# A change to a kernel

A Trainium2 kernel in Tile for eight cores. Each change is traced through the code before it is run; then its result is given, and at the end why.

## The inputs

From the reference program:

~~~python
D_MODEL = 1024
BATCH = 1
SEQ = 1024
DEPTH = 2
N_META = 16
BLOCK = 128
MLA_HEADS = 4
Q_LORA = 256
KV_LORA = 256
QK_NOPE = 128
QK_ROPE = 64
QK_HEAD = QK_NOPE + QK_ROPE
V_HEAD = 128
MLA_WIDTH = MLA_HEADS * V_HEAD
RET_HEADS = 4
RET_HEAD = 128
RET_WIDTH = RET_HEADS * RET_HEAD
MIX_WIDTH = MLA_WIDTH + RET_WIDTH
IN_SIZES = (Q_LORA, KV_LORA, QK_ROPE, RET_WIDTH, RET_WIDTH, RET_WIDTH, RET_WIDTH)
N_IN = sum(IN_SIZES)
D_FF = -(-(8 * D_MODEL) // (3 * 256)) * 256
ROPE_BASE = 10000.0
EPS = 1e-6
NEG_INF = -1e30
kernel_name = "hybrid_mla_retention_swiglu"
_drawn_inputs = setup_float32
def setup_float32(seed: int = 0) -> dict:
    key = jax.random.key(0)
    ks = jax.random.split(key, 20)
    def w(k, shape, fan_in):
        return jax.random.normal(k, shape, jnp.float32) * fan_in ** -0.5
    def gain(k, shape):
        return 1.0 + 0.02 * jax.random.normal(k, shape, jnp.float32)
    return {
        "x": jax.random.normal(ks[0], (BATCH, SEQ, D_MODEL), jnp.float32),
        "meta_tokens": jax.random.normal(ks[1], (N_META, D_MODEL), jnp.float32),
        "attn_norm_g": gain(ks[2], (DEPTH, D_MODEL)),
        "w_in": w(ks[3], (DEPTH, D_MODEL, N_IN), D_MODEL),
        "q_a_norm_g": gain(ks[4], (DEPTH, Q_LORA)),
        "w_q_b": w(ks[5], (DEPTH, Q_LORA, MLA_HEADS * QK_HEAD), Q_LORA),
        "kv_a_norm_g": gain(ks[6], (DEPTH, KV_LORA)),
        "w_kv_b": w(ks[7], (DEPTH, KV_LORA, MLA_HEADS * (QK_NOPE + V_HEAD)), KV_LORA),
        "q_norm_g": gain(ks[8], (DEPTH, QK_HEAD)),
        "k_norm_g": gain(ks[9], (DEPTH, QK_HEAD)),
        "mla_out_norm_g": gain(ks[10], (DEPTH, MLA_WIDTH)),
        "ret_norm_g": gain(ks[11], (DEPTH, RET_WIDTH)),
        "ret_norm_b": 0.02 * jax.random.normal(ks[12], (DEPTH, RET_WIDTH), jnp.float32),
        "w_out": w(ks[13], (DEPTH, MIX_WIDTH, D_MODEL), MIX_WIDTH),
        "ffn_norm_g": gain(ks[14], (DEPTH, D_MODEL)),
        "w_gate_up": w(ks[15], (DEPTH, D_MODEL, 2 * D_FF), D_MODEL),
        "w_down": w(ks[16], (DEPTH, D_FF, D_MODEL), D_FF),
    }
def setup_float32(seed=0):
    import zlib
    import numpy as np
    out = dict(_drawn_inputs(seed))
    spreads = {}
    factors = {'q_a_norm_g': 4.605,
     'q_norm_g': 4.995,
     'k_norm_g': 4.458,
     'mla_out_norm_g': 3.331,
     'ret_norm_g': 6.061,
     'ret_norm_b': 5.621,
     'ffn_norm_g': 3.393}
    for name, (base, spread) in spreads.items():
        noise = np.random.default_rng([zlib.crc32(name.encode()), seed]).standard_normal(out[name].shape)
        drawn = base * np.exp(spread * noise) if base else spread * noise
        out[name] = __import__('jax').numpy.asarray(drawn.astype(out[name].dtype))
    for name, factor in factors.items():
        out[name] = (out[name] * factor).astype(out[name].dtype)
    return out
def setup_inputs():
    return {k: jnp.asarray(v).astype(jnp.bfloat16) for k, v in setup_float32(0).items()}
~~~

## The kernel

This version passes the check below. Parts that the changes do not touch are left out, as marked.

~~~python
import ml_dtypes
import numpy as np
import concourse.bass as bass
import concourse.tile as tile
from concourse import mybir
from concourse.replica_groups import get_hbm_peer
F32 = mybir.dt.float32
BF = mybir.dt.bfloat16
FH = mybir.dt.float16
ACT = mybir.ActivationFunctionType
ALU = mybir.AluOpType
AX = mybir.AxisListType
ALL = ("core_a", "core_b", "hbm")
GROUPS = [list(range(8))]
T = 130
EPS = 1e-6
NEG = -1e30
def input_shard_spec():
    return {"x": (None, ALL, None), "meta_tokens": (ALL, None)}
def host_tables():
    gam = 1.0 - 2.0 ** (-5.0 - np.arange(4, dtype=np.float64))
    lg = np.log(gam)
    idx = np.arange(128, dtype=np.float64)
    ks = 128.0 ** -0.5
    t = {}
    rope = np.zeros((8, 128, 4, T), np.float32)
    mask = np.zeros((8, 128, 1024), np.float32)
    coef = np.zeros((8, 128, 40), np.float32)
    mmask = np.full((8, 128, 64), NEG, np.float32)
    mdec = np.zeros((8, 128, 64), np.float32)
    def ang(dim, pos):
        inv = (10000.0 ** (-np.arange(0, dim, 2, dtype=np.float32) / np.float32(dim))).astype(np.float32)
        return (pos.astype(np.float32)[:, None] * inv[None, :]).astype(np.float32)
    for c in range(8):
        pos = np.concatenate([16 + 128 * c + np.arange(128), np.array([2 * c, 2 * c + 1])])
        am = ang(64, pos)
        ar = ang(128, pos)
        rope[c, :, 0] = np.tile(np.cos(am).T, (4, 1))
        rope[c, :, 1] = np.tile(np.sin(am).T, (4, 1))
        rope[c, :, 2] = np.tile(np.cos(ar).T, (2, 1))
        rope[c, :, 3] = np.tile(np.sin(ar).T, (2, 1))
        q = 128 * c + np.arange(128)
        mask[c] = np.where(q[:, None] >= np.arange(1024)[None], 0.0, NEG)
        j = c + 1
        coef[c, :, 32:40] = np.exp((15 - 2 * c - np.arange(2))[None, :] * lg[:, None]).reshape(1, 8) * ks
        for i in range(8):
            if i < j:
                coef[c, :, i * 4:i * 4 + 4] = np.exp(128.0 * lg * (j - 1 - i))[None]
        for h in range(4):
            for i in range(2):
                n = 2 * c + i
                mmask[c, h * 32 + 2:h * 32 + 32] = 0.0
                for k in range(n + 1):
                    mmask[c, h * 32 + i, h * 16 + k] = 0.0
                    mdec[c, h * 32 + i, h * 16 + k] = np.exp((n - 15) * lg[h])
    t["rope"] = rope.reshape(8 * 128, 4 * T)
    t["mask"] = mask.reshape(8 * 128, 1024).astype(ml_dtypes.bfloat16)
    zeta = np.stack([np.exp((127 - idx) * lg[h]) * ks for h in range(4)], 1)
    t["percore"] = np.concatenate([coef, mmask, mdec, np.broadcast_to(zeta[None], (8, 128, 4)).astype(np.float32)], 2).reshape(8 * 128, 172)
    d = idx[None, :] - idx[:, None]
    dec = np.stack([np.where(d >= 0, np.exp(np.maximum(d, 0) * lg[h]), 0.0) * ks for h in range(4)], 1)
    xi = np.broadcast_to(np.stack([np.exp((idx + 1) * lg[h]) for h in range(4)])[None], (128, 4, 128))
    reph = np.zeros((128, 4, 128))
    for h in range(4):
        for k in range(16):
            reph[k, h, h * 16 + k] = 1.0
    t["cst"] = np.concatenate([a.reshape(128, -1) for a in (dec, xi, reph)], 1).astype(np.float16)
    def rot(D, n):
        m = np.zeros((128, 128))
        for b in range(n):
            for i in range(D // 2):
                m[b * D + i, b * D + i + D // 2] = -1.0
                m[b * D + i + D // 2, b * D + i] = 1.0
        return m
    r64, r128 = rot(64, 2), rot(128, 1)
    dup = np.zeros((128, 128))
    for p in range(2):
        for i in range(64):
            dup[i, p * 64 + i] = 1.0
    rdup = np.zeros((128, 128))
    rdup[0:64] = (r64 @ dup.T)[:, 0:64].T
    t["mats"] = np.concatenate([np.eye(128), r64.T, r128.T, dup, rdup], 1).astype(np.float16)
    op = np.zeros((128, 2, 128))
    op[0:64, 0] = 1.0
    op[64:, 1] = 1.0
    t["ones"] = np.concatenate([np.full((128, 128), 1 / 1024.0), np.full((128, 128), 1 / 256.0), np.ones((128, 128)),
                                op.reshape(128, 256), np.eye(128)], 1).astype(ml_dtypes.bfloat16)
    return t
def kernel(tc, ins, outs):
    nc = tc.nc
    V, S, G, P, SY = nc.vector, nc.scalar, nc.gpsimd, nc.tensor, nc.sync
    tabs = {k: nc.inline_tensor(np.ascontiguousarray(v), name="tab_" + k) for k, v in host_tables().items()}
    out = outs[0]
    pid = G.partition_id()
    half = (SY.partition_id() % 2) * 1408
    from contextlib import ExitStack
    with ExitStack() as st:
        cp = st.enter_context(tc.sbuf_pool(name="cst", bufs=1))
        wp = st.enter_context(tc.sbuf_pool(name="wts", bufs=1))
        ap_ = st.enter_context(tc.sbuf_pool(name="act", bufs=1))
        pp = st.enter_context(tc.psum_pool(name="ps", bufs=1))
        def mm(shape=(128, 512), dt=F32, n=None):
            return pp.tile(list(shape), dt, name="mm", tag="mm", bufs=8)
        SH = {"kh16": ("x16", 2), "rv16": ("x16", 2), "qh16": ("x16", 2), "rk_": ("rn", 1), "rqn": ("rn", 1), "sqn": ("sqn", 1),
              "sqn2": ("sqn", 1), "xt": ("b2k", 2), "mt": ("b2k", 2), "sq": ("b2k", 2), "om": ("b2k", 2), "hT": ("hg", 1), "identf": ("ident", 1), "onm": ("onm", 1), "on": ("on", 4),
              "sS0": ("aa", 1), "sS1": ("hg", 1)}
        def act(name, shape, dt, bufs=1):
            tag, bufs = SH.get(name, (name, bufs))
            return ap_.tile(list(shape), dt, name=name, tag=tag, bufs=bufs)
        def bc(ap, shape):
            return ap.to_broadcast(list(shape))
        st.enter_context(tc.manual_schedule(engines={mybir.EngineType.PE, mybir.EngineType.Activation, mybir.EngineType.DVE, mybir.EngineType.SP, mybir.EngineType.Pool}))
        ones = cp.tile([128, 768], BF, name="ones")
        S.dma_start(out=ones[:], in_=tabs["ones"][:, :])
        xt = act("xt", [128, 1024], BF)
        SY.dma_start(out=xt[:], in_=ins["x"][0])
        dum = cp.tile([128, 512], BF, name="dum")
        V.memset(dum[:], 0.0)
        epsc = cp.tile([128, 2], F32, name="epsc")
        V.memset(epsc[:, 0:1], EPS)
        V.memset(epsc[:, 1:2], 192 * EPS)
        def warm(n):
            pw = mm([128, 512])
            for i in range(n):
                P.matmul(pw[:], dum[:, 0:128], dum[:], start=True, stop=True)
        ga1 = cp.tile([16, 128], BF, name="ga1")
        SY.dma_start(out=ga1[:], in_=ins["attn_norm_g"].rearrange("l (k p) -> (l k) p", p=128))
        mt = act("mt", [2, 1024], BF)
        S.dma_start(out=mt[:], in_=ins["meta_tokens"][:, :])
        S.preload_act_table_set("natural_log_exp_and_others")
        rope = cp.tile([128, 4, T], F32, name="rope")
        G.dma_start(out=rope[:].rearrange("p a t -> p (a t)"), in_=tabs["rope"][bass.ds(pid * 128, 128), :])
        ga2 = cp.tile([12, 256], BF, name="ga2")
        V.memset(ga2[:], 0.0)
        gb = cp.tile([40, 128], BF, name="gb")
        off = {"k_norm_g": 8, "q_norm_g": 10}
        S.dma_start(out=ga2[0:4, 0:128], in_=ins["kv_a_norm_g"].rearrange("l (k p) -> (l k) p", p=128))
        SY.dma_start(out=ga2[8:10, 0:192], in_=ins["k_norm_g"][:, :])
        mats = cp.tile([128, 640], FH, name="mats")
        S.dma_start(out=mats[:], in_=tabs["mats"][:, :])
        pc = cp.tile([128, 172], F32, name="pc")
        G.dma_start(out=pc[:], in_=tabs["percore"][bass.ds(pid * 128, 128), :])
        mask = cp.tile([128, 1024], BF, name="mask")
        G.dma_start(out=mask[:], in_=tabs["mask"][bass.ds(pid * 128, 128), :])
        S.dma_start(out=ga2[4:8, 0:128], in_=ins["q_a_norm_g"].rearrange("l (k p) -> (l k) p", p=128))
        S.dma_start(out=ga2[10:12, 0:192], in_=ins["q_norm_g"][:, :])
        cst = cp.tile([128, 1536], FH, name="cst")
        r = 0
        for n, k in (("mla_out_norm_g", 8), ("ret_norm_g", 8), ("ret_norm_b", 8), ("ffn_norm_g", 16)):
            G.dma_start(out=gb[r:r + k, :], in_=ins[n].rearrange("l (k p) -> (l k) p", p=128))
            off[n] = r
            r += k
        ident = mats[:, 0:128]
        r64T, r128T, dupT, rdupT = [mats[:, 128 * i:128 * i + 128] for i in range(1, 5)]
        o1024, o256, o1 = [ones[:, 128 * i:128 * i + 128] for i in range(3)]
        opar = [ones[:, 384 + 128 * i:512 + 128 * i] for i in range(2)]
        identb = ones[:, 640:768]
        dec = cst[:, 0:512]
        xi = cst[:, 512:1024]
        reph = cst[:, 1024:1536]
        mzeta, mmask, mdec, zeta = pc[:, 32:40], pc[:, 40:104], pc[:, 104:168], pc[:, 168:172]
        qrz = cp.tile([128, 4, T], FH, name="qrz")
        V.memset(qrz[:], 0.0)
        pmz2 = cp.tile([128, 2, 128], FH, name="pmz2")
        V.memset(pmz2[:], 0.0)
        qmz = cp.tile([128, 3, 4, 32], FH, name="qmz")
        V.memset(qmz[:], 0.0)
        sz = cp.tile([128, 2, 128], FH, name="sz")
        V.memset(sz[:], 0.0)
        mallv = cp.tile([128, 512], FH, name="mallv")
        G.memset(mallv[:], 0.0)
        diag = cp.tile([128, 32, 128], FH, name="diag")
        def gains(nm, g_, n, w_=1):
            gf = cp.tile([128, w_, n], F32, name=nm + "f")
            pg = mm([128, w_, n], BF)
            for i in range(w_):
                P.transpose(pg[:, i], g_[:, 128 * i:128 * i + 128], identb[0:n, 0:n])
            V.tensor_copy(out=gf[:], in_=pg[:])
            return gf[:].rearrange("p w n -> p (w n)")
        for c in range(8):
            G.tensor_tensor(diag[:, 4 * c:4 * c + 4, :], bc(mats[:, 0:128].unsqueeze(1), [128, 4, 128]),
                            bc(pc[:, 4 * c:4 * c + 4].unsqueeze(2), [128, 4, 128]), op=ALU.mult)
        h = cp.tile([128, 8, T], F32, name="h")
        warm(5)
        psm = mm([128, 8, 2], BF)
        pst = [mm([128, 4, 128], BF), mm([128, 4, 128], BF)]
        for k in range(8):
            P.transpose(pst[k // 4][:, k % 4, :], xt[:, k * 128:(k + 1) * 128], identb)
        for k in range(8):
            P.transpose(psm[:, k, :], mt[:, k * 128:(k + 1) * 128], identb[0:2, 0:2])
        V.tensor_copy(out=h[:, 0:4, 0:128], in_=pst[0][:])
        S.copy(h[:, 4:8, 0:128], pst[1][:])
        V.tensor_copy(out=h[:, :, 128:130], in_=psm[:])
        GN = gains("ga1", ga1, 16)
        def ring(name, shape, tag="ring", bufs=7):
            return wp.tile(list(shape), BF, name=name, tag=tag, bufs=bufs)
        queue = []
        def wdma(out, in_, after=None):
            d = SY.dma_start(out=out, in_=in_)
            queue.append(d)
            if after is not None:
                tc.add_manual_dep(d.ins, after.ins.name, mybir.DependencyInfo(mybir.DependencyClass.Sync, mybir.DependencyReason.DATA),
                                  reason="behind the exchange")
            if len(queue) > 3:
                tc.add_manual_dep(d.ins, queue[-4].ins.name, mybir.DependencyInfo(mybir.DependencyClass.Sync, mybir.DependencyReason.DATA),
                                  reason="bounded queue")
        def wload(l):
            w = {"late": [], "later": []}
            win = ins["w_in"][l].rearrange("(k p) n -> p k n", p=128)
            wa = wp.tile([128, 8, 576], BF, name="wa", tag="wa", bufs=1)
            wdma(wa[:, :, 256:576], win[:, :, 256:576])
            wkv = wp.tile([128, 2, 1024], BF, name="wkv", tag="wkv", bufs=1)
            wdma(wkv[:], ins["w_kv_b"][l].rearrange("(k p) n -> p k n", p=128))
            wdma(wa[:, :, 0:256], win[:, :, 0:256])
            wq = wp.tile([128, 2, 768], BF, name="wq", tag="wq", bufs=1)
# ... lines 216 to 219 left out
                def rload(k, after=None, t=t, i=i):
                    wdma(t[:, k:k + 4], win[:, k:k + 4, 576 + 512 * i:1088 + 512 * i], after)
# ... lines 222 to 283 left out
        def powm(o, i, eps):
            S.activation(o, i, ACT.Ln, bias=epsc[:, 0:1] if eps == EPS else epsc[:, 1:2])
            S.activation(o, o, ACT.Exp, scale=-0.5)
        GRP = ((0, 3), (3, 3), (6, 2))
        class Norm:
            def __init__(self, gain, TT):
                self.gain, self.TT = gain, TT
                self.hg = act("hg", [128, 8, T], F32)
                self.sq = act("sq", [128, 8, T], BF)
                self.ps = None
            def feed(self, a, n):
                S.activation(self.sq[:, a:a + n, 0:self.TT], h[:, a:a + n, 0:self.TT], ACT.Square)
            def sums(self, a, n):
                if self.ps is None:
                    self.ps = mm([128, T])
                for k in range(a, a + n):
                    P.matmul(self.ps[:, 0:self.TT], o1024, self.sq[:, k, 0:self.TT], start=k == 0, stop=k == 7)
            def scale(self, a, n, eng):
                eng.tensor_tensor(self.hg[:, a:a + n, 0:self.TT], h[:, a:a + n, 0:self.TT],
                                bc(self.gain[:, a:a + n].unsqueeze(2), [128, n, self.TT]), op=ALU.mult)
            def finish(self):
                TT = self.TT
                warm(4)
                hn = act("hn", [128, 8, T], FH)
                rs = act("rs", [128, T], F32)
                powm(rs[:, 0:TT], self.ps[:, 0:TT], EPS)
                for a, n in ((0, 1), (1, 1), (2, 2), (4, 2)):
                    V.tensor_tensor(hn[:, a:a + n, 0:TT], self.hg[:, a:a + n, 0:TT],
                                    bc(rs[:, 0:TT].unsqueeze(1), [128, n, TT]), op=ALU.mult)
                for k in (6, 7):
                    V.scalar_tensor_tensor(hn[:, k, 0:TT], h[:, k, 0:TT], self.gain[:, k:k + 1], rs[:, 0:TT], op0=ALU.mult, op1=ALU.mult)
                return hn
        def lin(ps, w, c0, n, src, t0, t1):
            for k in range(8):
                P.matmul(ps, w[:, k, c0:c0 + n], src[:, k, t0:t1], start=k == 0, stop=k == 7)
        def lin_k(outs, src, TT):
            for k in range(8):
                for ps, w, cols in outs:
                    for i, c, n in cols:
                        P.matmul(ps[0:n, i, 0:TT], w[:, k, c:c + n], src[:, k, 0:TT], start=k == 0 and i == 0, stop=k == 7 and i == 1)
# ... lines 324 to 332 left out
        for l in range(2):
            first = l == 0
            TQ = T if first else 128
            hn = na.finish()
            KT = wp.tile([128, 2, 8, 3, T], FH, name="KT", tag="kt", bufs=1)
            VA = wp.tile([128, 8, 512], FH, name="VA", tag="vu", bufs=2)
            UA = wp.tile([128, 8, 528], FH, name="UA", tag="vu", bufs=2)
            ko, qo = off["k_norm_g"], off["q_norm_g"]
            go, bo = off["ret_norm_g"] + 4 * l, off["ret_norm_b"] + 4 * l
            def two(t, j, TT):
                if isinstance(t, list):
                    return t[j][:, :, 0:TT]
                return t[:, j, 0:2 * T].rearrange("p (a t) -> p a t", a=2)[:, :, 0:TT]
            def linear(w_, nm_, TT, js, pb):
                for j in js:
                    for i in range(2):
                        lin(two(pb, j, TT)[:, i], w_[nm_], 256 * j + 128 * i, 128, hn, 0, TT)
# ... lines 350 to 375 left out
            if first:
                V.tensor_copy(out=ga2[:, 192:256], in_=ga2[:, 128:192])
                GA = gains("ga2", ga2, 12, 2)
# ... lines 379 to 423 left out
            def q_sum():
                for j in range(2):
                    psq = mm([128, 2, T])
                    for i in range(2):
                        P.matmul(psq[:, i, 0:TQ], o1, sqn2[:, 2 * j + i, 0:TQ], start=True, stop=False)
                        P.matmul(psq[:, i, 0:TQ], opar[i], sqr[:, j, 0:TQ], start=False, stop=True)
                    powm(rqn[:, 2 * j:2 * j + 2, 0:TQ], psq[:, :, 0:TQ], 192 * EPS)
            def q_rope():
                prt = mm([128, 2, T])
                for j in range(2):
                    P.matmul(prt[:, j, 0:TQ], r64T, qr16[:, j, 0:TQ], start=True, stop=True)
                t1 = act("t1", [128, 2, T], F32, bufs=2)
                t2 = act("t2", [128, 2, T], F32, bufs=2)
                V.tensor_tensor(t1[:, :, 0:TQ], qr16[:, :, 0:TQ], bc(rope[:, 0:1, 0:TQ], [128, 2, TQ]), op=ALU.mult)
                V.tensor_tensor(t2[:, :, 0:TQ], prt[:, :, 0:TQ], bc(rope[:, 1:2, 0:TQ], [128, 2, TQ]), op=ALU.mult)
                V.tensor_tensor(t1[:, :, 0:TQ], t1[:, :, 0:TQ], t2[:, :, 0:TQ], op=ALU.add)
                return t1
            def q_norm(j, t1):
                V.scalar_tensor_tensor(qn[:, 2 * j:2 * j + 2, 0:TQ], two(pq, j, TQ), GA[:, qo + l:qo + l + 1],
                                       rqn[:, 2 * j:2 * j + 2, 0:TQ], op0=ALU.mult, op1=ALU.mult)
                for p_ in range(2):
                    sl = slice(64 * p_, 64 * p_ + 64)
                    V.tensor_tensor(qrz[sl, 2 * j + p_, 0:TQ], t1[sl, j, 0:TQ], rqn[sl, 2 * j + p_, 0:TQ], op=ALU.mult)
# ... lines 447 to 477 left out
            S.copy(mvsend[:], pvm[:])
            with tc.collective(replica_groups=GROUPS, shared_outs=[KT[:], VA[:], mallv[:]], sems=4, stream="kv") as cc:
                inc = []
                for j in range(2):
                    inc.append(cc.remote_dma_broadcast_einops(KT[:, j].rearrange("p r a t -> p r (a t)"),
                                                              ksend[:, j].rearrange("p a t -> p (a t)"),
                                                              remote_sem=cc.sems[j], repeat="R p f -> S p R f"))
                i3 = cc.remote_dma_broadcast_einops(mallv[0:16, :], mvsend[:], remote_sem=cc.sems[3], repeat="R p f -> S (R p) f")
                inc.append(cc.remote_dma_broadcast_einops(VA[:], vsend[:], remote_sem=cc.sems[2], repeat="R p f -> S p R f"))
                for j in range(2):
                    cc.wait_inc(cc.sems[j], inc[j], acquire=[KT[:, j]])
                cc.wait_inc(cc.sems[3], i3, acquire=[mallv[:]])
                cc.wait_inc(cc.sems[2], inc[2], acquire=[VA[:]])
            for i, f in enumerate(w["late"]):
                f(klast if i == 1 else None)
            def rk_lin(j):
                if j or first:
                    while len(prk) <= j:
                        prk.append(mm([128, 2, T]))
                    linear(w, "rk", T, (j,), prk)
            def rk_copy(j):
                S.copy(kh16[:, 2 * j:2 * j + 2, :], two(prk, j, T))
            def rot(src, j, TT):
                pr = mm([128, 2, T])
                for i in range(2):
                    P.matmul(pr[:, i, 0:TT], r128T, src[:, 2 * j + i, 0:TT], start=True, stop=True)
                return pr
            def rk_rope(j):
                pr = rot(kh16, j, T)
                t1 = act("t1", [128, 2, T], F32, bufs=2)
                t2 = act("t2", [128, 2, T], F32, bufs=2)
                V.tensor_tensor(t1[:], two(prk, j, T), bc(rope[:, 2:3, :], [128, 2, T]), op=ALU.mult)
                V.tensor_tensor(t2[:], pr[:], bc(rope[:, 3:4, :], [128, 2, T]), op=ALU.mult)
                V.tensor_tensor(kh[:, 2 * j:2 * j + 2, :], t1[:], t2[:], op=ALU.add)
            def rv_lin(j):
                pv_ = mm([128, 2, T])
                for i in range(2):
                    lin(pv_[:, i], w["rv"], 256 * j + 128 * i, 128, hn, 0, T)
                S.copy(rv16[:, 2 * j:2 * j + 2, :], pv_[:])
# ... lines 517 to 519 left out
            def u_k():
                pkt = mm([128, 4, 128], FH)
                for i in range(4):
                    P.transpose(pkt[:, i, :], kh[:, i, 0:128], ident)
                V.tensor_tensor(kz[:], pkt[:], bc(zeta.unsqueeze(2), [128, 4, 128]), op=ALU.mult)
            def u_v():
                pv2 = mm([128, 4, 128], FH)
                for i in range(4):
                    P.transpose(pv2[:, i, :], rv16[:, i, 0:128], ident)
                S.copy(rv[:], pv2[:])
                G.tensor_tensor(usend[:, 512:520].rearrange("p (h t) -> p h t", h=4), kh[:, :, 128:130],
                                mzeta.rearrange("p (h t) -> p h t", h=4), op=ALU.mult)
                G.tensor_copy(out=usend[:, 520:528].rearrange("p (h t) -> p h t", h=4), in_=rv16[:, :, 128:130])
            def u_send():
                pu = mm([128, 4, 128])
                for i in range(4):
                    P.matmul(pu[:, i, :], kz[:, i, :], rv[:, i, :], start=True, stop=True)
                ucp = S.copy(usend[:, 0:512], pu[:].rearrange("p a f -> p (a f)"))
                with tc.collective(replica_groups=GROUPS, shared_outs=[UA[:]], sems=1, stream="u") as cc:
                    i2 = cc.remote_dma_broadcast_einops(UA[:], usend[:], remote_sem=cc.sems[0], repeat="R p f -> S p R f")
                    cc.wait_inc(cc.sems[0], i2, acquire=[UA[:]])
                for i, f in enumerate(w["later"]):
                    f(ucp if i == 0 else None)
                fload(l, w, None if first else ucp)
# ... lines 544 to 548 left out
            def rq_lin(j):
                ps = mm([128, 2, T])
                for i in range(2):
                    lin(ps[:, i, 0:TQ], w["rq"], 256 * j + 128 * i, 128, hn, 0, TQ)
                S.copy(qh16[:, 2 * j:2 * j + 2, 0:TQ], ps[:, :, 0:TQ])
            def rq_rot(j):
                pr = rot(qh16, j, TQ)
                t1 = act("t1", [128, 2, T], F32, bufs=2)
                t2 = act("t2", [128, 2, T], F32, bufs=2)
                V.tensor_tensor(t1[:, :, 0:TQ], qh16[:, 2 * j:2 * j + 2, 0:TQ], bc(rope[:, 2:3, 0:TQ], [128, 2, TQ]), op=ALU.mult)
                V.tensor_tensor(t2[:, :, 0:TQ], pr[:, :, 0:TQ], bc(rope[:, 3:4, 0:TQ], [128, 2, TQ]), op=ALU.mult)
                V.tensor_tensor(qh[:, 2 * j:2 * j + 2, 0:TQ], t1[:, :, 0:TQ], t2[:, :, 0:TQ], op=ALU.add)
                G.tensor_tensor(qx[:, 2 * j:2 * j + 2], qh[:, 2 * j:2 * j + 2, 0:128], xi.rearrange("p (h t) -> p h t", h=4)[:, 2 * j:2 * j + 2],
                                op=ALU.mult)
            def rg_lin(j):
                ps = mm([128, 2, T])
                for i in range(2):
                    lin(ps[:, i, 0:TQ], w["rg"], 256 * j + 128 * i, 128, hn, 0, TQ)
                return lambda: V.tensor_scalar(sg[:, 2 * j:2 * j + 2, 0:TQ], ps[:, :, 0:TQ], -40.0, None, op0=ALU.max)
            def silu_gate(j):
                th = act("th", [128, 2, T], F32, bufs=2)
                sj = sg[:, 2 * j:2 * j + 2, 0:TQ]
                S.activation(th[:, :, 0:TQ], sj, ACT.Exp, scale=-1.0)
                S.activation(th[:, :, 0:TQ], th[:, :, 0:TQ], ACT.Ln, bias=1.0)
                S.activation(th[:, :, 0:TQ], th[:, :, 0:TQ], ACT.Exp, scale=-1.0)
                G.tensor_tensor(sj, th[:, :, 0:TQ], sj, op=ALU.mult)
                G.tensor_tensor(sgb[:, 2 * j:2 * j + 2, 0:TQ], sj, bc(GB[:, bo + 2 * j:bo + 2 * j + 2].unsqueeze(2), [128, 2, TQ]), op=ALU.mult)
                G.tensor_tensor(sj, sj, bc(GB[:, go + 2 * j:go + 2 * j + 2].unsqueeze(2), [128, 2, TQ]), op=ALU.mult)
            def inner():
                psr = mm([128, 4, 128])
                for i in range(4):
                    P.matmul(psr[:, i, :], kh[:, i, 0:128], qh[:, i, 0:128], start=True, stop=True)
                V.tensor_tensor(srt[:], psr[:], dec.rearrange("p (h t) -> p h t", h=4), op=ALU.mult)
# ... lines 582 to 590 left out
            def metascores(j):
                psm_ = mm([128, 2, 16])
                for i in range(2):
                    hh = 2 * j + i
                    P.matmul(psm_[:, i, :], qn[:, hh, 0:128], KT[:, j, :, i, 128:130], start=True, stop=False)
                    P.matmul(psm_[:, i, :], qrz[:, hh, 0:128], KT[:, j, :, 2, 128:130], start=False, stop=True)
                V.tensor_reduce(mx[:, 2 * j:2 * j + 2], psm_[:], axis=AX.X, op=ALU.max)
                S.copy(smm[:, 2 * j:2 * j + 2], psm_[:])
            def scores(hh):
                mh = act("mh", [128, 2], F32, bufs=2)
                sS = act("sS%d" % (hh % 2), [128, 1024], F32)
                for a in range(2):
                    pS = mm([128, 512])
                    P.matmul(pS[:], qn[:, hh, 0:128], KT[:, hh // 2, 4 * a:4 * a + 4, hh % 2, 0:128], start=True, stop=False)
                    P.matmul(pS[:], qrz[:, hh, 0:128], KT[:, hh // 2, 4 * a:4 * a + 4, 2, 0:128], start=False, stop=True)
                    V.tensor_tensor_reduce(out=sS[:, 512 * a:512 * a + 512], in0=pS[:], in1=mask[:, 512 * a:512 * a + 512], scale=1.0,
                                           scalar=mx[:, hh:hh + 1], op0=ALU.add, op1=ALU.max, accum_out=mh[:, a:a + 1])
                V.tensor_scalar(nb[:, hh:hh + 1], mh[:, 1:2], mh[:, 0:1], -sc, op0=ALU.max, op1=ALU.mult)
                hd["S", hh] = sS
            def probs(hh):
                pr_ = act("pr_", [128, 1024], FH, bufs=2)
                S.activation(pr_[:], hd["S", hh][:], ACT.Exp, bias=nb[:, hh:hh + 1], scale=sc, accum_out=ssum[:, hh:hh + 1])
                S.activation(pmz2[:, hh % 2, 0:16], smm[:, hh, :], ACT.Exp, bias=nb[:, hh:hh + 1], scale=sc, accum_out=ssum[:, 4 + hh:5 + hh])
                s_ = ssum[:, hh:hh + 1]
                hd["P", hh] = pr_
            def turn(hh):
                pT = mm([128, 8, 128], FH)
                for i in range(8):
                    P.transpose(pT[:, i, :], hd["P", hh][:, 128 * i:128 * i + 128], ident)
                pX = mm([128, 128], FH)
                P.transpose(pX[:], pmz2[:, hh % 2, :], ident)
                pt = act("pt", [128, 8, 128], FH, bufs=2)
                V.tensor_copy(out=pt[:], in_=pT[:])
                ptm = act("ptm", [128, 128], FH, bufs=2)
                V.tensor_copy(out=ptm[:], in_=pX[:])
                hd["T", hh] = (pt, ptm)
            def values(hh):
                pt, ptm = hd["T", hh]
                hd["O", hh] = mm([128, 128])
                po = hd["O", hh][:]
                P.matmul(po, ptm[:], mallv[:, 128 * hh:128 * hh + 128], start=True, stop=False)
                for i in range(8):
                    P.matmul(po, pt[:, i, :], VA[:, i, 128 * hh:128 * hh + 128], start=False, stop=i == 7)
            def rms_rows(po_, l2, ss, nm, eng=None):
                junk = act("osq", [128, 128], BF)
                S.activation(junk[:], po_, ACT.Square, scale=128.0 ** -0.5, accum_out=ss)
                S.activation(ss, ss, ACT.Ln, bias=l2)
                S.activation(ss, ss, ACT.Exp, scale=-0.5)
                o = act(nm, [128, 128], FH, bufs=2)
                if eng is V:
                    V.tensor_scalar(o[:], po_, ss, None, op0=ALU.mult)
                else:
                    S.activation(o[:], po_, ACT.Copy, scale=ss)
                return o
            def on_a(hh, eng=None):
                s_ = ssum[:, hh:hh + 1]
                V.tensor_tensor(s_, s_, ssum[:, 4 + hh:5 + hh], op=ALU.add)
                V.tensor_scalar(oss[:, 4 + hh:5 + hh], s_, s_, EPS, op0=ALU.mult, op1=ALU.mult)
                hd["N", hh] = rms_rows(hd["O", hh][:], oss[:, 4 + hh:5 + hh], oss[:, hh:hh + 1], "on", eng)
            def yout(hh, eng=None):
                pY = mm([128, 128], FH)
                P.transpose(pY[:], hd["N", hh][:], ident)
                if eng is V:
                    V.tensor_scalar(y[:, hh, 0:128], pY[:], GB[:, mo + hh:mo + hh + 1], None, op0=ALU.mult)
                else:
                    S.activation(y[:, hh, 0:128], pY[:], ACT.Copy, scale=GB[:, mo + hh:mo + hh + 1])
            def stack(src, nm, n=128):
                ps = mm([128, 128])
                for hh in range(4):
                    P.matmul(ps[:], reph[0:n, 128 * hh:128 * hh + 128], src[0:n, 128 * hh:128 * hh + 128], start=hh == 0, stop=hh == 3)
                b = act(nm, [128, 128], FH)
                V.tensor_copy(out=b[:], in_=ps[:])
                return b
# ... lines 664 to 671 left out
                def done():
                    V.scalar_tensor_tensor(mv[:, 0:nh, 0], mv[:, 0:nh, 0], -1.0, mv[:, 0:nh, 1], op0=ALU.mult, op1=ALU.mult)
                    for i in range(nh):
                        if dve:
                            V.tensor_scalar(o[:, i, :], po_[:, i, :], mv[:, i, 1:2], mv[:, i, 0:1], op0=ALU.mult, op1=ALU.add)
                        else:
                            S.activation(o[:, i, :], po_[:, i, :], ACT.Identity, scale=mv[:, i, 1:2], bias=mv[:, i, 0:1])
                return done
            def metatok():
                um = act("um", [128, 2, 4, 16], FH)
                for i in range(2):
                    G.tensor_copy(out=um[:, i].rearrange("p h (r t) -> p h r t", r=8),
                                  in_=UA[:, :, 512 + 8 * i:520 + 8 * i].rearrange("p r (h t) -> p h r t", h=4))
                hd["um"] = um
            def metaturn():
                um = hd["um"]
                pmt = mm([16, 8, 128], FH)
                for i in range(8):
                    P.transpose(pmt[:, i, :], um[:, i // 4, i % 4, :], ident)
                return pmt
            def metacopy(pmt):
                kvm = act("kvm", [16, 8, 128], FH)
                V.tensor_copy(out=kvm[:], in_=pmt[:])
                hd["kvm"] = kvm
            def metastate():
                kvm = hd["kvm"]
                pu0 = mm([128, 4, 128])
                for i in range(4):
                    P.matmul(pu0[:, i, :], kvm[:, i, :], kvm[:, 4 + i, :], start=True, stop=True)
                u0 = act("u0", [128, 4, 128], FH)
                S.copy(u0[:], pu0[:])
                return u0
            def state_a(p):
                hd["st", p] = mm([128, 2, 128])
                for i in range(2 * p, 2 * p + 2):
                    for c in range(7):
                        P.matmul(hd["st", p][:, i % 2, :], diag[:, 4 * c + 4 + i, :], UA[:, c, 128 * i:128 * i + 128], start=i % 2 == 0 and c == 0,
                                 stop=False)
            sst = act("sst", [128, 4, 128], FH)
            def state_b(u0, p):
                for i in range(2 * p, 2 * p + 2):
                    P.matmul(hd["st", p][:, i % 2, :], diag[:, i, :], u0[:, i, :], start=False, stop=i % 2 == 1)
                o = sst[:, 2 * p:2 * p + 2]
                if p:
                    V.tensor_copy(out=o, in_=hd["st", p][:])
                else:
                    S.copy(o, hd["st", p][:])
            orn = act("orn", [128, 4, 128], FH)
            def cross(p):
                por = mm([128, 2, 128])
                for i in range(2 * p, 2 * p + 2):
                    P.matmul(por[:, i % 2, :], srt[:, i, :], rv[:, i, :], start=True, stop=False)
                    P.matmul(por[:, i % 2, :], qx[:, i, :], sst[:, i, :], start=False, stop=True)
                return gnorm(por, 2, orn[:, 2 * p:2 * p + 2], p)
            def yret(p):
                sl = slice(2 * p, 2 * p + 2)
                prT = mm([128, 2, 128], FH)
                for i in range(2):
                    P.transpose(prT[:, i, :], orn[:, 2 * p + i, :], ident)
                tt = act("tt", [128, 2, 128], F32, bufs=2)
                V.tensor_tensor(tt[:], prT[:], sg[:, sl, 0:128], op=ALU.mult)
                V.tensor_tensor(y[:, 4 + 2 * p:6 + 2 * p, 0:128], tt[:], sgb[:, sl, 0:128], op=ALU.add)
            def mq_q():
                for i, src in enumerate((qn, qrz)):
                    G.tensor_copy(out=qmz[:, i, :, 0:2], in_=src[:, :, 128:130])
            def mq_scores():
# ... lines 738 to 751 left out
            def mq_mla():
                vst = stack(mallv, "vst")
                pzt = mm([128, 128], FH)
                P.transpose(pzt[:], sz[:, 0, :], ident)
                szt = act("szt", [128, 128], FH, bufs=2)
                V.tensor_copy(out=szt[:], in_=pzt[:])
                hd["mq"] = szt, vst
            def mq_mla_o():
                szt, vst = hd["mq"]
                pom = mm([128, 128])
                P.matmul(pom[:], szt[:], vst[:], start=True, stop=True)
                sume = hd["sume"]
                hd["onm"] = rms_rows(pom[:], sume[:, 1:2], sume[:, 2:3], "onm")
            def mq_mla_y():
                pmT = mm([128, 128], FH)
                P.transpose(pmT[:], hd["onm"][:], ident)
                v0 = pmT[:].rearrange("p (h i) -> p h i", h=4)
                V.tensor_tensor(y[:, 0:4, 128:130], v0[:, :, 0:2], bc(GB[:, mo:mo + 4].unsqueeze(2), [128, 4, 2]), op=ALU.mult)
            def mq_k():
                G.tensor_copy(out=qmz[:, 2, :, 0:2], in_=qh[:, :, 128:130])
            def mq_ret():
                prm = mm([128, 64])
                P.matmul(prm[:], qmz[:, 2].rearrange("p h i -> p (h i)"), hd["um"][:, 0].rearrange("p h k -> p (h k)"), start=True, stop=True)
                V.tensor_tensor(sz[:, 1, 0:64], prm[:], mdec, op=ALU.mult)
                hd["rst"] = stack(hd["kvm"][:, 4:8].rearrange("p a f -> p (a f)"), "rst", 16)
            def mq_ret_t():
                pzt = mm([128, 128], FH)
                P.transpose(pzt[:], sz[:, 1, :], ident)
                szt = act("szt", [128, 128], FH, bufs=2)
                V.tensor_copy(out=szt[:], in_=pzt[:])
                hd["mr"] = szt
            def mq_ret_o():
                pom = mm([128, 1, 128])
                P.matmul(pom[:, 0, :], hd["mr"][:], hd["rst"][:], start=True, stop=True)
                hd["orm"] = act("orm", [128, 1, 128], FH)
                return gnorm(pom, 1, hd["orm"], True)
            def mq_ret_y():
                orm = hd["orm"]
                pmT = mm([128, 128], FH)
                P.transpose(pmT[:], orm[:, 0, :], ident)
                v1 = pmT[:].rearrange("p (h i) -> p h i", h=4)
                tm = act("tm", [128, 4, 2], F32)
                V.tensor_tensor(tm[:], v1[:, :, 0:2], sg[:, :, 128:130], op=ALU.mult)
                V.tensor_tensor(y[:, 4:8, 128:130], tm[:], sgb[:, :, 128:130], op=ALU.add)
            def acc3():
                return [mm([128, 3, T]) for g in range(3)]
            pg3 = []
            ko = (0, 1, 2, 3, 4, 5, 6, 7) if first else (0, 1, 4, 5, 6, 7, 2, 3)
            def wout(ks, gs=(0, 1, 2)):
                if not pg3:
                    pg3.extend(acc3())
                for g in gs:
                    o0, n = GRP[g]
                    for k in ks:
                        for i in range(n):
                            oc = o0 + i
                            wt = w["o%d" % (k // 4)][:, k % 4]
                            P.matmul(pg3[g][:, i, 0:TQ], wt[:, 128 * oc:128 * oc + 128], y[:, k, 0:TQ], start=k == ko[0] and i == 0,
                                     stop=k == ko[-1] and i == n - 1)
            if first:
# ... lines 812 to 821 left out
                GB = gains("gb", gb, 40)
# ... lines 823 to 846 left out
            metascores(0)
            scores(0)
            scores(1)
            probs(0)
            metascores(1)
            if first:
                scores(2)
                probs(1)
                u_k()
                rv_lin(0)
                turn(0)
                rv_lin(1)
                scores(3)
                u_v()
                values(0)
                probs(2)
                u_send()
                turn(1)
                probs(3)
                on_a(0)
                rq_lin(0)
                turn(2)
                values(1)
                on_a(1)
                rq_lin(1)
                rq_rot(0)
                metatok()
                turn(3)
                values(2)
                on_a(2)
                g0 = rg_lin(0)
                pmt = metaturn()
                metacopy(pmt)
                rq_rot(1)
                mq_k()
                u0 = metastate()
                values(3)
                mq_scores()
                inner()
                g0()
                state_a(0)
                state_b(u0, 0)
                silu_gate(0)
                g1 = rg_lin(1)
                g1()
                state_a(1)
                state_b(u0, 1)
                silu_gate(1)
                c0 = cross(0)
                mq_mla()
                c1 = cross(1)
                mq_ret()
                warm(2)
                c0()
                mq_mla_o()
                c1()
                mq_ret_t()
                yout(0)
                yout(1)
                warm(2)
                yret(0)
                on_a(3)
                yout(2)
                gm = mq_ret_o()
                mq_mla_y()
                yret(1)
                wout((0, 1))
                yout(3)
                gm()
                wout((2, 3))
                mq_ret_y()
            else:
                pmt = metaturn()
                metacopy(pmt)
                scores(2)
                probs(1)
                g1 = rg_lin(1)
                u0 = metastate()
                turn(0)
                scores(3)
                g1()
                probs(2)
                turn(1)
                state_a(0)
                values(0)
                probs(3)
                inner()
                state_b(u0, 0)
                state_a(1)
                silu_gate(1)
                c0 = cross(0)
                state_b(u0, 1)
                values(1)
                turn(2)
                on_a(0)
                c1 = cross(1)
                c0()
                turn(3)
                on_a(1)
                c1()
                warm(3)
                values(2)
                yout(0)
                on_a(2)
                values(3)
                yret(0)
                yout(1)
                on_a(3)
                wout((0,))
                yret(1)
                wout((1, 4, 5))
                yout(2, V)
                wout((6, 7))
                warm(2)
                yout(3, V)
            nf = Norm(GB[:, off["ffn_norm_g"] + 8 * l:off["ffn_norm_g"] + 8 * l + 8], TQ)
            for g, (o0, n) in enumerate(GRP):
                wout(ko[4:] if first else ko[6:], (g,))
                V.tensor_tensor(h[:, o0:o0 + n, 0:TQ], h[:, o0:o0 + n, 0:TQ], pg3[g][:, 0:n, 0:TQ], op=ALU.add)
                nf.feed(o0, n)
                if g < 2:
                    nf.scale(o0, n, (G, V)[g])
            warm(3)
            for o0, n in GRP:
                nf.sums(o0, n)
            hf = nf.finish()
            aa = act("aa", [128, 22, T], BF)
            def gate_up(src, i, c0, n):
                pg = mm([128, 2, T])
                pu_ = mm([128, 2, T])
                if i == 0 and src is hf:
                    lin_k([(pg, w["g0"], [(0, 0, 128), (1, 128, 128)]), (pu_, w["g0"], [(0, 256, 128), (1, 384, 128)])], src, TQ)
                for j in range(0 if i == 0 and src is hf else n):
                    lin(pg[:, j, 0:TQ], w["g%d" % i], 128 * j, 128, src, 0, TQ)
                for j in range(0 if i == 0 and src is hf else n):
                    lin(pu_[:, j, 0:TQ], w["g%d" % i], 256 + 128 * j, 128, src, 0, TQ)
                th = act("th", [128, 2, T], F32, bufs=2)
                S.activation(th[:, 0:n, 0:TQ], pg[:, 0:n, 0:TQ], ACT.Tanh, scale=0.5)
                tg = act("tg", [128, 2, T], F32, bufs=2)
                V.scalar_tensor_tensor(tg[:, 0:n, 0:TQ], th[:, 0:n, 0:TQ], 1.0, pg[:, 0:n, 0:TQ], op0=ALU.add, op1=ALU.mult)
                V.tensor_tensor(aa[:, c0:c0 + n, 0:TQ], pu_[:, 0:n, 0:TQ], tg[:, 0:n, 0:TQ], op=ALU.mult)
            if not first:
                for i in range(11):
                    gate_up(hf, i, 2 * i, 2)
                break
            def to_peer(pairs, stream):
                with tc.collective(replica_groups=GROUPS, shared_outs=[o for o, i_ in pairs], sems=len(pairs), stream=stream) as cc:
                    for arm in tc.SwitchCoreId([mybir.EngineType.Pool], n=128):
                        to = get_hbm_peer(arm.pa)
                        for q, (o, i_) in enumerate(pairs):
                            cc.remote_dma(o, i_, remote_sem=cc.sems[q], pid=to.peer_pid, routing_id=to.peer_routing_id,
                                          dma_engine_mask=to.peer_dma_mask)
                    for q, (o, i_) in enumerate(pairs):
                        cc.wait_inc(cc.sems[q], 16, acquire=[o])
            hfp = act("hfp", [128, 8, T], FH)
            yrecv = act("yrecv", [128, 8, T], FH)
            to_peer([(hfp[:], hf[:])], "p")
            for src, c0 in ((hf, 0), (hfp, 11)):
                for i in range(3):
                    gate_up(src, i, c0 + 2 * i, 2)
            for i in range(3, 6):
                for src, c0 in ((hfp, 11), (hf, 0)):
                    gate_up(src, i, c0 + 2 * i, 2 if i < 5 else 1)
            S.preload_act_table_set("natural_log_exp_and_others")
            w2 = wload(1)
            def down(acc, g, c0):
                o0, n = GRP[g]
                for k in range(11):
                    for i in range(n):
                        P.matmul(acc[g][:, i, :], w["d%d" % (k // 4)][:, k % 4, 128 * (o0 + i):128 * (o0 + i) + 128], aa[:, c0 + k, :],
                                 start=k == 0 and i == 0, stop=k == 10 and i == n - 1)
            ysend = act("y", [128, 8, T], FH)
            pgp = acc3()
            for g, (o0, n) in enumerate(GRP):
                down(pgp, g, 11)
                V.tensor_scalar(ysend[:, o0:o0 + n, :], pgp[g][:, 0:n, :], 0.5, None, op0=ALU.mult)
            to_peer([(yrecv[:, o0:o0 + n, :], ysend[:, o0:o0 + n, :]) for o0, n in GRP], "q")
            na = Norm(GN[:, 8:16], T)
            pgo = acc3()
            for g, (o0, n) in enumerate(GRP):
                down(pgo, g, 0)
                V.tensor_tensor(h[:, o0:o0 + n, :], h[:, o0:o0 + n, :], yrecv[:, o0:o0 + n, :], op=ALU.add)
                V.scalar_tensor_tensor(h[:, o0:o0 + n, :], pgo[g][:, 0:n, :], 0.5, h[:, o0:o0 + n, :], op0=ALU.mult, op1=ALU.add)
                na.feed(o0, n)
                if g < 2:
                    na.scale(o0, n, (G, V)[g])
                if g:
                    na.sums(*GRP[g - 1])
            warm(3)
            na.sums(*GRP[2])
            w = w2
        identf = act("tt", [128, 2, 128], F32, bufs=2)[:, 0, :]
        V.tensor_copy(out=identf, in_=identb)
        hT = act("hT", [128, 1024], F32)
        for a in range(2):
            pf = mm([128, 4, 128])
            for k in range(4):
                P.transpose(pf[:, k, :], h[:, 4 * a + k, 0:128], identf)
            S.copy(hT[:, 512 * a:512 * a + 512], pf[:].rearrange("p a f -> p (a f)"))
        ev = [wp.tile([128, 2, 8, 256], BF, name="ev0", tag="wa", bufs=1), wp.tile([128, 2, 8, 256], BF, name="ev1", tag="vu", bufs=2)]
        om = act("om", [128, 4, 256], BF)
        pieces = [(q, 0, 256) for q in range(4)]
        for q, c0, n in pieces:
            pd = mm([128, n])
            for k in range(22):
                a = 22 * q + k
                P.matmul(pd[:], aa[:, k, 0:128], w["d%d" % (a // 16)][:, a % 16, c0:c0 + n], start=k == 0, stop=k == 21)
            V.scalar_tensor_tensor(om[:, q, c0:c0 + n], pd[:], 0.5, hT[:, 256 * q + c0:256 * q + c0 + n], op0=ALU.mult, op1=ALU.add)
        evf = [ev[q // 2][:, q % 2].rearrange("p r f -> p (r f)")[:, 8 * c0:8 * c0 + 8 * n].rearrange("p (r f) -> p r f", r=8) for q, c0, n in pieces]
        with tc.collective(replica_groups=GROUPS, shared_outs=evf, sems=4, stream="o") as cc:
            inc = [cc.remote_dma_broadcast_einops(evf[i], om[:, q, c0:c0 + n], remote_sem=cc.sems[i], repeat="R p f -> S p R f")
                   for i, (q, c0, n) in enumerate(pieces)]
            for i in range(4):
                cc.wait_inc(cc.sems[i], inc[i], acquire=[evf[i]])
        for i, (q, c0, n) in enumerate(pieces):
            SY.dma_start(out=out[0].rearrange("(r p) f -> p r f", p=128)[:, :, 256 * q + c0:256 * q + c0 + n], in_=evf[i])
~~~

## The check

Each version is built for the chip and then run in the instruction-level simulator with its race detector on. The run must end, and the outputs must be finite and agree with the reference within bounds. A version can fail by a data race, a semaphore race, a deadlock, NaN or inf, wrong values, a read of memory that it has not written, or a refusal by the build. The simulator fills memory that was never written with NaN and refuses most reads of bytes that still belong to an earlier tile. Tile gives a tile its slot at its first write; tiles of one tag take their slots in the order in which the code first writes them, while other ready work may be reordered; a deadlock over slots is found when the kernel is built.

## Change 1, to the kernel above

~~~diff
--- before.py
+++ after.py
@@ -3,7 +3,7 @@
 import concourse.bass as bass
 import concourse.tile as tile
 from concourse import mybir
-from concourse.replica_groups import get_hbm_peer
+from concourse.replica_groups import get_cc_xor_peer_info, get_hbm_peer
 F32 = mybir.dt.float32
 BF = mybir.dt.bfloat16
 FH = mybir.dt.float16
@@ -1054,9 +1054,15 @@
             V.scalar_tensor_tensor(om[:, q, c0:c0 + n], pd[:], 0.5, hT[:, 256 * q + c0:256 * q + c0 + n], op0=ALU.mult, op1=ALU.add)
         evf = [ev[q // 2][:, q % 2].rearrange("p r f -> p (r f)")[:, 8 * c0:8 * c0 + 8 * n].rearrange("p (r f) -> p r f", r=8) for q, c0, n in pieces]
         with tc.collective(replica_groups=GROUPS, shared_outs=evf, sems=4, stream="o") as cc:
-            inc = [cc.remote_dma_broadcast_einops(evf[i], om[:, q, c0:c0 + n], remote_sem=cc.sems[i], repeat="R p f -> S p R f")
-                   for i, (q, c0, n) in enumerate(pieces)]
-            for i in range(4):
-                cc.wait_inc(cc.sems[i], inc[i], acquire=[evf[i]])
+            for arm in tc.SwitchCoreId([mybir.EngineType.Pool], n=128):
+                rank = arm.logical % 8
+                to = get_cc_xor_peer_info(arm.logical, rank)
+                for i, (q, c0, n) in enumerate(pieces):
+                    cc.remote_dma(evf[i][:, rank, :], om[:, q, c0:c0 + n], remote_sem=cc.sems[i], pid=to.peer_pid, routing_id=to.peer_routing_id,
+                                  dma_engine_mask=to.peer_dma_mask)
+                if rank == 0:
+                    inc = sum(get_cc_xor_peer_info(arm.logical + r, r).peer_dma_mask.bit_count() for r in range(8))
+                    for i in range(4):
+                        cc.wait_inc(cc.sems[i], inc, acquire=[evf[i]])
         for i, (q, c0, n) in enumerate(pieces):
             SY.dma_start(out=out[0].rearrange("(r p) f -> p r f", p=128)[:, :, 256 * q + c0:256 * q + c0 + n], in_=evf[i])
~~~

### Trace

1. The diff by hunk.
   - Import: adds `get_cc_xor_peer_info` beside `get_hbm_peer`. No buffer is touched.
   - Send, final exchange (stream "o"): `remote_dma_broadcast_einops(evf[i], om[:, q, c0:c0 + n], ...)` becomes, per arm of `tc.SwitchCoreId([Pool], n=128)`, four `cc.remote_dma` calls into `evf[i][:, rank, :]`. It touches `om` (tag "b2k"), `ev0` (tag "wa"), `ev1` (tag "vu") and `cc.sems[0..3]`.
   - Wait: four `cc.wait_inc(cc.sems[i], inc[i], acquire=[evf[i]])` on every core become four waits under `if rank == 0`, with a summed `inc`.
   - The closing stores from `evf[i]` to `out` are unchanged. No pool tag, tile shape or PSUM bank changes.

2. Shapes of the new send. `pieces` is `[(0,0,256),(1,0,256),(2,0,256),(3,0,256)]`. For q=0, `ev[0][:, 0]` is [128, 8, 256], flattened to 2048, sliced 0:2048 and refolded as r=8 by f=256. So `evf[0]` is [128, 8, 256] and `evf[0][:, rank, :]` is [128, 256]. The source `om[:, 0, 0:256]` is [128, 256]. For q=3, `ev[1][:, 1]` gives the same shapes. Both sides are BF in SBUF, the partition is dim 0, and each row is 512 contiguous bytes. The shapes agree.

3. Who receives? The second argument of `get_cc_xor_peer_info(arm.logical, rank)` is named as a xor distance, with `rank = arm.logical % 8`. For logical 0 the peer is 0 xor 0 = 0, itself. For logical 3 it is 3 xor 3 = 0. For logical 7 it is 7 xor 7 = 0. In a later group, logical 13 has rank 5 and 13 xor 5 = 8. So all eight cores of a group send to the core of rank 0, and no line addresses any other receiver. The old form, `R p f -> S p R f`, delivered every source R to every destination S.

4. Do the eight writes on rank 0 collide? Sender 0 fills `evf[i][:, 0, :]`, sender 3 row 3, sender 7 row 7. The rows are disjoint, eight times 256 columns, which covers all 2048 columns of each piece on rank 0. Row r then goes to output rows `(r p)`, the same place where the old broadcast put source r. On rank 0 the buffer is complete and nothing overlaps.

5. Semaphore values on rank 0. Each sender issues one `remote_dma` per piece on `cc.sems[i]`. The passing `to_peer` waits for 16 after one such call with `to.peer_dma_mask`. The new sum is `peer_dma_mask.bit_count()` over `get_cc_xor_peer_info(arm.logical + r, r)` for r=0..7, with `arm.logical` divisible by 8. For r=3 and logical 0 it takes sender 3 with distance 3, exactly the pair that sender 3 used. If each call raises the semaphore by its mask's bit count, the total is the exact sum of all eight, and no subset of senders can reach it. The 16 in `to_peer` would then need a 16-bit mask for the HBM peer; the printed lines do not give the masks. The Trainium skill, on DMA, states that only the full increment means that all data landed, and the sum asks for the full count. Nothing printed makes the count wrong.

6. Is the wait inside the arm legal? `to_peer` places its waits after the arms, whereas this version places them inside an arm, where `SwitchCoreId` names only Pool. The printed lines do not show on which engine `wait_inc` runs. A build refusal is conceivable but follows from no printed line.

7. Order on the sender: `om` is written by `V.scalar_tensor_tensor(om[:, q, ...])` and read by the send in the collective, a dependency on the same tile in either form. Nothing writes `om` afterwards. The source side closes there.

8. Slots on rank 0: `ev0` takes the single "wa" slot and `ev1` one of two "vu" slots. `shared_outs=evf` is unchanged, so the declaration of what peers may write is as before. The risk that remote bytes arrive under an older tile is handled by the same declaration.

9. Now the stores. On which cores do they run? `for i, (q, c0, n) in enumerate(pieces): SY.dma_start(out=..., in_=evf[i])` stands outside the `with` and outside any arm. There is no test of `rank` there. So SP on cores 1 to 7 also reads `evf[0]` to `evf[3]`, all 8 rows of 256 columns.

10. Who writes those bytes on core 3 before that read? Candidates are listed by name. `ev[0]` and `ev[1]` are created just above and appear only in `evf`. No memset, copy or local DMA writes them. Core 3's own `remote_dma` names `evf[i][:, 3, :]` but targets the core of rank 0 through `pid=to.peer_pid`. Every other sender targets rank 0 as well, by step 3. So not one row, not even its own, is written on core 3. The same holds for cores 1, 2, 4, 5, 6 and 7.

11. What lies there instead? The slot of tag "wa" held `wa`, the [128, 8, 576] weight tile loaded by `wdma(wa[:, :, 256:576], ...)`; `ev0` has 4096 elements per partition and `wa` 4608, so the bytes are of the earlier `wa`. The "vu" slot held `wg6` or `wg7`. These bytes still belong to earlier tiles, since the new tile's first write never happens on the core. By the stated check, such a read is refused.

12. Could something on those cores stop or wait? They skip `if rank == 0`, so they have no `wait_inc` on stream "o" and no `acquire` of `evf`. SP goes on as soon as its ordinary dependencies clear. That removes a hang, since their semaphores are never awaited, but leaves the read with no producer.

13. Might `out` be one tensor that only rank 0 needs to write? In the passing code each core stores the whole of `out`, 8 row blocks by 1024 columns, with nothing ordering the cores. So each core holds its own copy. Even if only rank 0's copy were compared, the seven other cores still execute the read in step 9, and the refusal concerns the read itself. If the bytes were not tracked by tile, stale weights would land in seven copies, finite but wrong.

14. Weighing. Rank 0's gather is coherent: rows disjoint, count complete. The waits inside an arm are an unproved build risk. The certain fault, on every schedule, is the unconditional store on seven cores from `evf`, which nothing writes there. The forecast is a read of memory that still holds another tile's data, met at the first closing `SY.dma_start` of a core other than rank 0; wrong values in those copies would rank second.

Verdict before the run: it reads memory that it has not written, or goes out of bounds (chance of passing: 20 in 100).

### Result

The version read memory that it had not written, or went out of bounds.

~~~text
concourse.bass_interp.WorkerFailure: Worker process crashed during simulation: 2 (exit code 1), 3 (exit code 1), 7 (exit code 1)
Worker 2 raised RuntimeError: Attempt to read data for sbuf tensor ev0_3810 (id: 337) accessed memory that's potentially conflicting with
- wa_1812 (line 210, id: 186)
(The other workers' errors are in this exception's `raised`, and on stderr.)
~~~

## Why change 1 failed

Another version passed the same check. Against the failing version:

~~~diff
--- before.py
+++ after.py
@@ -1044,6 +1044,8 @@
                 P.transpose(pf[:, k, :], h[:, 4 * a + k, 0:128], identf)
             S.copy(hT[:, 512 * a:512 * a + 512], pf[:].rearrange("p a f -> p (a f)"))
         ev = [wp.tile([128, 2, 8, 256], BF, name="ev0", tag="wa", bufs=1), wp.tile([128, 2, 8, 256], BF, name="ev1", tag="vu", bufs=2)]
+        for t in ev:
+            G.memset(t[:], 0.0)
         om = act("om", [128, 4, 256], BF)
         pieces = [(q, 0, 256) for q in range(4)]
         for q, c0, n in pieces:
~~~

The message names a read of `ev0` whose bytes still belong to `wa`, both of tag "wa" with `bufs=1`.

The change sends every piece with `to = get_cc_xor_peer_info(arm.logical, rank)` and `rank = arm.logical % 8`, so all eight senders address the core of rank 0. The old `repeat="R p f -> S p R f"` filled `evf[i]` on every core, which protected the same stores in the passing kernel. `SY.dma_start(..., in_=evf[i])` stands outside the arms and runs on all cores. On the other seven nothing writes `ev`.

No wait saves them: `cc.wait_inc` under `if rank == 0` only declares a count. After the join a dependent waits for the largest total, and the join pads the other arms up to it. The read goes ahead with no producer. Workers 2, 3 and 7 are named; 4, 5, 6 and 8 likely share the fault.

The deciding rule, that bytes of an earlier tile may not be read, comes from the check's text and the message.

`G.memset(t[:], 0.0)` gives `ev` a local write on each core. It silences the check: seven cores store zeros, and no data reaches them. Since that passes, their copies of `out` are evidently not compared. On a chip (not run) stale bytes of the earlier tiles would go only into those copies, while rank 0 gathers all rows, so likely only the checker objects.

The trace in hindsight. Steps 9 and 10 decided it: stores on every core, writes only on rank 0.

Step 12 is false in "since their semaphores are never awaited", and in letting SP go on "as soon as its ordinary dependencies clear". A dependent after the join waits for the largest count over the arms, and the join pads the other cores up to it; the store is let through by that padding.

The open doubt of step 6 about waits inside an arm is settled: `wait_inc` executes nothing there, and the build accepted it. Step 5 left the masks open, and step 3 guessed the peer from a function name; the repaired version's pass supports both on rank 0. Step 13's doubt is settled as far as a pass shows: seven zeroed copies did not fail the check. Step 11's `wa` is the tile in the message.

To carry over. When a broadcast is replaced by sends to one rank, check every unconditional reader of the receive buffer on the other cores: find which bytes that core itself has received or written. A wait declared only in one arm does not supply them.
